# A change to a kernel

A Trainium2 kernel in Tile. Each change is traced through the code before it is run; then its result is given, and at the end why.

## The inputs

From the reference program:

~~~python
D_MODEL = 1024
BATCH = 1
SEQ = 512
DEPTH = 1
MIX_WIDTH = D_MODEL
NSA_WIDTH = MIX_WIDTH // 2
NSA_HEAD_DIM = 64
NSA_HEADS = NSA_WIDTH // NSA_HEAD_DIM
NSA_KV_HEADS = 2
NSA_GROUP = NSA_HEADS // NSA_KV_HEADS
NSA_KV_WIDTH = NSA_KV_HEADS * NSA_HEAD_DIM
CMP_STRIDE = 16
CMP_BLOCK = 2 * CMP_STRIDE
CMP_HIDDEN = 4 * NSA_HEAD_DIM
SEL_BLOCK = 64
N_SELECT = 16
WINDOW = 512
Q_BLOCK = 128
FORCED_SCORE = 1.0e4
MLSTM_WIDTH = MIX_WIDTH - NSA_WIDTH
MLSTM_HEADS = 4
MLSTM_V_DIM = MLSTM_WIDTH // MLSTM_HEADS
MLSTM_QK_DIM = MLSTM_V_DIM // 2
MLSTM_QK_WIDTH = MLSTM_HEADS * MLSTM_QK_DIM
MLSTM_CHUNK = 64
CONV_WIDTH = 4
REL_BUCKETS = 32
REL_MAX_DISTANCE = 128
MEM_TOKENS = 256
XATTN_HEADS = 4
XATTN_HEAD_DIM = D_MODEL // XATTN_HEADS
D_FF = -(-8 * D_MODEL // (3 * 256)) * 256
NORM_EPS = 1e-6
NEG_INF = -1.0e30
IN_WIDTH = sum(IN_SIZES)
IN_OFFSETS = tuple(int(o) for o in np.cumsum(IN_SIZES)[:-1])
kernel_name = 'hymba_nsa_mlstm_hybrid_layer'
~~~

The reference program's inputs, by name, type and shape:

~~~text
x: float32 [1, 512, 1024]
mem: float32 [1, 256, 1024]
rel_bias: float32 [8, 32]
mix_norm_pre: float32 [1, 1024]
w_in: float32 [1, 1024, 2848]
cmp_pos_k: float32 [1, 32, 64]
cmp_pos_v: float32 [1, 32, 64]
cmp_w1_k: float32 [1, 2048, 256]
cmp_w2_k: float32 [1, 256, 64]
cmp_w1_v: float32 [1, 2048, 256]
cmp_w2_v: float32 [1, 256, 64]
conv_w: float32 [1, 4, 512]
conv_b: float32 [1, 512]
mlstm_gate_bias: float32 [1, 2, 4]
mlstm_norm: float32 [1, 512]
w_out: float32 [1, 1024, 1024]
mix_norm_post: float32 [1, 1024]
xattn_norm_pre: float32 [1, 1024]
mem_norm: float32 [1, 1024]
w_xq: float32 [1, 1024, 1024]
w_xkv: float32 [1, 1024, 2048]
w_xo: float32 [1, 1024, 1024]
xattn_norm_post: float32 [1, 1024]
ffn_norm_pre: float32 [1, 1024]
w_gate_up: float32 [1, 1024, 5632]
w_down: float32 [1, 2816, 1024]
ffn_norm_post: float32 [1, 1024]
~~~

## The kernel

This version passes the check below. Parts that the changes do not touch are left out, as marked.

~~~python
import math
from contextlib import ExitStack
import concourse.bass as bass
import concourse.tile as tile
from concourse import mybir
from concourse._compat import with_exitstack
F32 = mybir.dt.float32
F32R = mybir.dt.float32r
AF = mybir.ActivationFunctionType
OP = mybir.AluOpType
AX = mybir.AxisListType
P = 128
S = 512
D = 1024
NT = S // P
KT = D // P
HD = 64
NH = 8
M = 256
FF = 2816
EPS = 1e-6
BIG = 1.0e30
DBG = None
# ... lines 24 to 40 left out
def hybrid_layer(ctx, tc, a, out):
    nc = tc.nc
    ENT = ctx.enter_context
    cst = ENT(tc.tile_pool(name="cst", bufs=1))
    rp = ENT(tc.tile_pool(name="rp", bufs=2))
    wp = ENT(tc.tile_pool(name="wp", bufs=4))
    tp = ENT(tc.tile_pool(name="tp", bufs=6))
    sl = ENT(tc.tile_pool(name="sl", bufs=6))
    gp = ENT(tc.tile_pool(name="gp", bufs=42))
    sm = ENT(tc.tile_pool(name="sm", bufs=1))
    dr = ENT(tc.tile_pool(name="dr", bufs=1, space=bass.MemoryType.DRAM))
    psum = tc.tile_pool(name="psA", bufs=1, space=bass.MemoryType.PSUM, reuse_waits="tile")
    ps = psum.__enter__()
    late = [False]
    BUFS = {"sc": 3, "tr": 2, "pv": 1, "d": 2}
    x, mem = a["x"][0], a["mem"][0]
    def dbg(name, ap):
        if DBG is not None:
            DBG(nc, name, ap)
    def bank(tag, name=None):
        if late[0]:
            return ps.tile([P, 512], F32, tag="b", name=name or "bk_" + tag, bufs=8)
        return ps.tile([P, 512], F32, tag=tag, name=name or "bk_" + tag, bufs=BUFS[tag])
    def slot(shape, dt=F32, name="slot"):
        return sl.tile(shape, dt, tag="S", name=name)
    def gran(shape=(P, 512), dt=F32, name="gran"):
        return gp.tile(list(shape), dt, tag="G", name=name)
    def w4(shape, dt=F32, name="w4"):
        return wp.tile(shape, dt, tag="W", name=name)
    def x4(shape, dt=F32, name="x4"):
        return tp.tile(shape, dt, tag="T", name=name)
    def rawt(shape, name="raw"):
        return rp.tile(shape, F32, tag="raw", name=name)
    def small(shape, name, bufs=2):
        return sm.tile(shape, F32, tag=name, name=name, bufs=bufs)
    def split(hi, lo, src, eng=None, scale=None):
        if scale is None:
            nc.scalar.activation(hi, src, AF.Copy)
            (eng or nc.vector).tensor_tensor(lo, src, hi.bitcast(F32), op=OP.subtract)
        else:
            nc.scalar.activation(hi, src, AF.Copy, scale=scale)
            nc.vector.scalar_tensor_tensor(lo, src, scale, hi.bitcast(F32), op0=OP.mult, op1=OP.subtract)
    def kview(w):
        return w.rearrange("(k p) c -> p k c", p=P)
    w_in = a["w_in"][0]
    wv = kview(w_in)
    cc = cst.tile([P, 257], F32, name="cc")
    nc.scalar.dma_start(cc[:, 0:128], a["consts"][:, 0:128])
    ident, cmask, rowmask = cc[:, 0:128], cc[:, 128:256], cc[:, 256:257]
    mhalf = cst.tile([P, 8], F32, name="mhalf")
    nc.vector.memset(mhalf, -0.5)
    def gain_bc(ap):
        g = [gran(name="gain") for _ in range(2)]
        for n in range(2):
            nc.scalar.dma_start(g[n], ap[:, 512 * n:512 * n + 512].to_broadcast([P, 512]))
        return g
    class Big:
        def __init__(self, name="hT"):
            self.h = [slot([P, 4, 512], F32R, name=name + "h") for _ in range(2)]
            self.l = [slot([P, 4, 512], F32R, name=name + "l") for _ in range(2)]
        def hi(self, k, c0=0, c1=512):
            return self.h[k // 4][:, k % 4, c0:c1]
        def lo(self, k, c0=0, c1=512):
            return self.l[k // 4][:, k % 4, c0:c1]
        def store(self, g, c0, c1, src):
            split(self.h[g][:, :, c0:c1], self.l[g][:, :, c0:c1], src)
    class Fine:
        def __init__(self, name, n=512):
            self.name, self.n, self.t = name, n, {}
        def get(self, k):
            if k not in self.t:
                if self.n == 512:
                    self.t[k] = tuple(gran((P, 512), F32R, name=self.name + q) for q in "hl")
                else:
                    g = gran((P, 2, self.n), F32R, name=self.name)
                    self.t[k] = (g[:, 0, :], g[:, 1, :])
            return self.t[k]
        def hi(self, k, c0=0, c1=None):
            return self.get(k)[0][:, c0:c1 or self.n]
        def lo(self, k, c0=0, c1=None):
            return self.get(k)[1][:, c0:c1 or self.n]
    def rstd_of(ss, n, scale=None):
        e = small([P, n], "rs_e", 4)
        if scale is None:
            nc.vector.tensor_scalar(e, ss, EPS, None, op0=OP.add)
        else:
            nc.vector.tensor_scalar(e, ss, scale, EPS, op0=OP.mult, op1=OP.add)
        r = small([P, n], "rs_r", 4)
        nc.gpsimd.tensor_tensor(r, e, mhalf[:, 0:n], op=OP.pow)
        return r
    def prenorm(xi, i, gain, H, tag="tr"):
        ss = small([P, 1], "ss", 4)
        xn = x4([P, D], name="xn")
        nc.scalar.activation(xn, xi, AF.Square, scale=1.0 / 32.0, accum_out=ss)
        r = rstd_of(ss, 1)
        for g in range(2):
            c = slice(512 * g, 512 * g + 512)
            nc.vector.scalar_tensor_tensor(xn[:, c], xi[:, c], r, gain[g], op0=OP.mult, op1=OP.mult)
            b = bank(tag, "bk_pn")
            for k in range(4):
                kk = 4 * g + k
                nc.tensor.transpose(b[:, 128 * k:128 * k + 128], xn[:, 128 * kk:128 * kk + 128], ident)
            b3 = b.rearrange("p (k t) -> p k t", k=4)
            H.store(g, 128 * i, 128 * i + 128, b3)
    def postnorm(srcs, gain, xi, xo, ss2=None):
        t = x4([P, D], name="pn")
        if ss2 is None:
            ss2 = small([P, 2], "ss2", 4)
            todo = (0, 1)
        else:
            todo = (1,)
        for n in todo:
            nc.scalar.activation(t[:, 512 * n:512 * n + 512], srcs[n], AF.Square, scale=1.0 / 32.0,
                                 accum_out=ss2[:, n:n + 1])
        ss = small([P, 1], "ss", 4)
        nc.vector.tensor_tensor(ss, ss2[:, 0:1], ss2[:, 1:2], op=OP.add)
        r = rstd_of(ss, 1)
        for n in range(2):
            c = slice(512 * n, 512 * n + 512)
            nc.vector.scalar_tensor_tensor(t[:, c], srcs[n], r, gain[n], op0=OP.mult, op1=OP.mult)
            nc.gpsimd.tensor_tensor(xo[:, c], t[:, c], xi[:, c], op=OP.add)
    def mm3(o, wh, wl, xh, xl, start, stop):
        nc.tensor.matmul(o, lhsT=wl, rhs=xh, start=start, stop=False)
        nc.tensor.matmul(o, lhsT=wh, rhs=xl, start=False, stop=False)
        nc.tensor.matmul(o, lhsT=wh, rhs=xh, start=False, stop=stop)
    def dense_T(*args, **kw):
        for _ in dense_tiles(*args, **kw):
            pass
    def dense_tiles(w, c0, nt, X, evac, n=512, tag="d", eng=None):
        raw = rawt([P, KT, 128 * nt])
        nc.sync.dma_start(raw, kview(w)[:, :, c0:c0 + 128 * nt])
        for j in range(nt):
            hi, lo = w4([P, KT, P], F32R, name="whi"), w4([P, KT, P], F32R, name="wlo")
            split(hi, lo, raw[:, :, 128 * j:128 * j + 128], eng)
            b = bank(tag, "bk_dT")
            for k in range(KT):
                mm3(b[:, 0:n], hi[:, k], lo[:, k], X.hi(k), X.lo(k), k == 0, k == KT - 1)
            evac(j, b)
            yield
    def dense_N(w, c0, X, nt, evac, tag="d"):
        banks = [bank(tag, "bk_dN") for _ in range(nt)]
        for g in range(2):
            raw = rawt([P, 4, 512])
            nc.sync.dma_start(raw, kview(w)[:, 4 * g:4 * g + 4, c0:c0 + 512])
            for q in range(2):
                hi, lo = w4([P, 2, 512], F32R, name="whi"), w4([P, 2, 512], F32R, name="wlo")
                split(hi, lo, raw[:, 2 * q:2 * q + 2, :])
                for i in range(nt):
                    for k in range(2):
                        kk = 4 * g + 2 * q + k
                        t = (128 * i, 128 * i + 128)
                        mm3(banks[i], X.hi(kk, *t), X.lo(kk, *t), hi[:, k], lo[:, k], kk == 0, kk == KT - 1)
        for i in range(nt):
            evac(i, banks[i])
    H = Big()
    g_row = gran((1, 2, 256), name="g_row")
    g_row2 = gran((1, 2, 256), name="g_row")
    ones = cst.tile([1, P], F32, name="ones")
    nc.vector.memset(ones, 1.0)
    g_in = []
    for n, g in enumerate((g_row, g_row2)):
        nc.scalar.dma_start(g.rearrange("o a b -> o (a b)"), a["mix_norm_pre"][:, 512 * n:512 * n + 512])
        b = bank("tr", "bk_g")
        nc.tensor.matmul(b, lhsT=ones, rhs=g.rearrange("o a b -> o (a b)"), start=True, stop=True)
        t = gran(name="gain")
        nc.vector.tensor_copy(t, b)
        g_in.append(t)
    gb = cst.tile([P, 8], F32, name="gb")
    nc.scalar.dma_start(gb, a["mlstm_gate_bias"][0].rearrange("(o i) h -> o (i h)", o=1).to_broadcast([P, 8]))
    gt_all = cst.tile([P, NT, 24], F32, name="gt_all")
    gl = cst.tile([P, NT, 8], F32, name="gl")
    vst = [gran((P, 4, P), F32R, name="vst") for _ in range(NT)]
    mvx = []
    wa, wm = [], []
    xin = [None] * NT
    def load_x(i):
        if i % 2 == 0:
            xin[i] = slot([P, 2, D], name="xin")
            xin[i + 1] = xin[i][:, 1, :]
            xin[i] = xin[i][:, 0, :]
        nc.sync.dma_start(xin[i], x[128 * i:128 * i + 128, :])
    def load_a(g):
        raw = rawt([P, 4, 288])
        k = slice(4 * g, 4 * g + 4)
        nc.sync.dma_start(raw[:, :, 0:128], wv[:, k, 896:1024])
        nc.sync.dma_start(raw[:, :, 128:280], wv[:, k, 1152:1304])
        nc.sync.dma_start(raw[:, :, 280:288], wv[:, k, 2328:2336])
        for k in range(4):
            hi, lo = gran((P, 288), F32R, name="wah"), gran((P, 288), F32R, name="wal")
            split(hi, lo, raw[:, k, :])
            wa.append((hi, lo))
    def load_m(g):
        raw = rawt([P, 4, 512])
        nc.sync.dma_start(raw, wv[:, 4 * g:4 * g + 4, 1816:2328])
        for k in range(4):
            hi, lo = gran((P, 512), F32R, name="wmh"), gran((P, 512), F32R, name="wml")
            split(hi, lo, raw[:, k, :])
            wm.append((hi, lo))
    load_x(0)
# ... lines 240 to 270 left out
    rbT = cst.tile([33, NH], F32, name="rbT")
# ... lines 272 to 275 left out
    for c0, c1 in ((0, 512), (512, 640)):
        b = bank("tr", "bk_rb")
        nc.tensor.matmul(b[0:8, 0:c1 - c0], lhsT=rbT, rhs=oh[:, c0:c1], start=True, stop=True)
        nc.scalar.activation(fb[:, c0:c1], b[0:8, 0:c1 - c0], AF.Copy)
    fd = dr.tile([P, NH, 640], F32, name="fd")
    nc.scalar.dma_start(fd.rearrange("p h y -> h p y"), fb.rearrange("h (o y) -> h o y", o=1).to_broadcast([NH, P, 640]))
    nB = {}
    def load_bias(h):
        nB[h] = gran(name="nB")
        nc.sync.dma_start(nB[h], bass.AP(tensor=fd.tensor, offset=fd.offset + 127 + 640 * h,
                                           ap=[[NH * 640 - 1, P], [1, 512]]))
    for h in range(4):
        load_bias(h)
    posT = {}
    for n in ("k", "v"):
        pt = small([16, P], "pt", 1)
        nc.scalar.dma_start(pt, a["cmp_pos_" + n][0].rearrange("(j r) d -> j (r d)", r=2))
        b = bank("tr", "bk_pos")
        nc.tensor.transpose(b[:, 0:16], pt, ident[0:16, 0:16])
        posT[n] = cst.tile([P, 16], F32, name="posT" + n)
        nc.vector.tensor_copy(posT[n], b[:, 0:16])
    Xb = {}
    def ev_kcvc(j, b):
        n = "kv"[j]
        Xb[n] = [gran((P, 8, 64), name="Xb") for _ in range(2)]
        for X in Xb[n]:
            nc.gpsimd.memset(X, 0.0)
        for kv in range(2):
            for r in range(2):
                full = b[64 * kv:64 * kv + 64, :].rearrange("p (b j r) -> p r j b", r=2, j=8)
                pt = posT[n][64 * r:64 * r + 64, :]
                for q in range(2):
                    nc.vector.tensor_tensor(Xb[n][q][64 * r:64 * r + 64, :, 32 * kv:32 * kv + 31],
                                            full[:, r, :, q:q + 31],
                                            pt[:, 8 * q:8 * q + 8].rearrange("p (j o) -> p j o", o=1).to_broadcast([64, 8, 31]),
                                            op=OP.add)
    def stack_k(src, A, B, s):
        nc.scalar.activation(A[0:64], src, AF.Copy, scale=s)
        nc.scalar.activation(A[64:128], src, AF.Copy, scale=s)
        for q in range(2):
            nc.vector.scalar_tensor_tensor(B[64 * q:64 * q + 64], src, s, A[64 * q:64 * q + 64].bitcast(F32),
                                           op0=OP.mult, op1=OP.subtract)
    def stack_q(b, dst, odd, scale):
        r0, r1 = (64, 0) if odd else (0, 64)
        src = b[r0:r0 + 64, :]
        nc.scalar.activation(dst[r0:r0 + 64], src, AF.Copy, scale=scale)
        nc.vector.scalar_tensor_tensor(dst[r1:r1 + 64], src, scale, dst[r0:r0 + 64].bitcast(F32),
                                       op0=OP.mult, op1=OP.subtract)
    kst = {}
    def ev_k(br):
        def f(j, b):
            for kv in range(2):
                A, B = gran((P, 512), F32R, name="kA"), gran((P, 512), F32R, name="kB")
                stack_k(b[64 * kv:64 * kv + 64, :], A, B, 1.0)
                kst[br, kv] = (A, B)
        return f
    qst = {}
    def ev_q(base):
        def f(j, b):
            for o in range(2):
                t = gran((P, 512), F32R, name="qst")
                stack_q(b, t, o, -0.125)
                qst[base + 2 * j + o] = t
        return f
    kcmp = cst.tile([P, 64], F32, name="kcmp")
    vz = cst.tile([P, 2, 4, 64], F32, name="vz")
    nc.gpsimd.memset(vz, 0.0)
    def compress(n):
        w1 = kview(a["cmp_w1_" + n][0])
        hb = [bank("d", "bk_hb") for _ in range(2)]
        for g in range(2):
            raw = rawt([P, 8, 256])
            nc.sync.dma_start(raw, w1[:, 8 * g:8 * g + 8, :])
            for k in range(8):
                kk = 8 * g + k
                for c in range(2):
                    nc.tensor.matmul(hb[c][:, 0:64], lhsT=raw[:, k, 128 * c:128 * c + 128], rhs=Xb[n][g][:, k, :],
                                     start=kk == 0, stop=kk == 15)
        hid = small([P, 2, 64], "hid", 1)
        th = small([P, 2, 64], "th", 1)
        for c in range(2):
            nc.scalar.activation(th[:, c, :], hb[c][:, 0:64], AF.Tanh, scale=0.5)
            nc.vector.scalar_tensor_tensor(hid[:, c, :], th[:, c, :], 1.0, hb[c][:, 0:64], op0=OP.add, op1=OP.mult)
        w2 = small([P, 2, 2, 64], "w2")
        for q in range(2 if n == "k" else 1):
            nc.scalar.dma_start(w2[:, :, q, :], a["cmp_w2_" + n][0].rearrange("(c p) d -> p c d", p=P))
        b = bank("d", "bk_cmp")
        if n == "k":
            for c in range(2):
                nc.tensor.matmul(b[:, 0:64], lhsT=w2[:, c].rearrange("p q d -> p (q d)"), rhs=hid[:, c, :],
                                 start=c == 0, stop=c == 1)
            nc.scalar.activation(kcmp, b[:, 0:64], AF.Copy, scale=0.5)
        else:
            hid4 = gran((P, 4, P), name="hid4")
            nc.vector.tensor_copy(hid4.rearrange("p v (g b) -> p v g b", g=4),
                                  hid.rearrange("p c (v o b) -> p (c v) o b", v=2, o=1).to_broadcast([P, 4, 4, 32]))
            for kv in range(2):
                for c in range(2):
                    nc.tensor.matmul(b[:, 64 * kv:64 * kv + 64], lhsT=hid4[:, 2 * c + kv, :],
                                     rhs=w2[:, c, 0, :], start=c == 0, stop=c == 1)
                for g in range(4):
                    nc.scalar.activation(vz[32 * g:32 * g + 32, kv, g, :], b[32 * g:32 * g + 32, 64 * kv:64 * kv + 64],
                                         AF.Copy, scale=0.5)
    dense_T(w_in, 512, 2, H, ev_kcvc)
# ... lines 380 to 390 left out
    nc.scalar.activation(e_, e_, AF.Exp, scale=-1.0)
# ... lines 392 to 402 left out
    for c, dst in ((0, ir), (4, lr)):
# ... lines 404 to 417 left out
    rd = dr.tile([4, 512], F32, name="rd")
    nc.scalar.dma_start(rd, rr)
    nc.vector.tensor_tensor(ir, ir, br_, op=OP.subtract)
    nc.scalar.activation(mr, mr, AF.Exp, scale=-1.0)
    idx = {}
    ub = cst.tile([P, 14, 4], F32, name="ub")
# ... lines 424 to 442 left out
    pcT = cst.tile([P, NT, P], F32, name="pcT")
    def compressed(kv, i):
        nv = 7 + 8 * i
        n = 4
        h0 = 4 * kv
        b = bank("sc", "bk_pc")
        b3 = b[:, 0:128].rearrange("p (h c) -> p h c", c=32)
        for h in range(n):
            nc.tensor.matmul(b3[:, h, :], lhsT=qst[h0 + h][:, 128 * i:128 * i + 128].bitcast(F32),
                             rhs=kcmp[:, 32 * kv:32 * kv + 32], start=True, stop=True)
        pc = small([P, n, 32], "pc")
        nc.gpsimd.memset(pc, 0.0)
        x0 = 384 - 128 * i + 31
        for h in range(n):
            nc.vector.tensor_tensor(pc[:, h, 0:nv], b3[:, h, 0:nv], nB[h0 + h][:, x0:x0 + 16 * (nv - 1) + 1:16], op=OP.add)
        mn = small([P, n, 1], "mn")
        v = pc[:, :, 0:nv]
        nc.vector.tensor_reduce(mn, v, axis=AX.X, op=OP.min)
        nc.vector.tensor_tensor(v, v, mn.to_broadcast([P, n, nv]), op=OP.subtract)
        nc.scalar.activation(v, v, AF.Exp, scale=-1.0)
        sc = small([P, n, 1], "sc")
        nc.vector.tensor_reduce(sc, v, axis=AX.X, op=OP.add)
        cf = small([P, n, 1], "cf")
        nc.vector.reciprocal(cf, sc)
        nc.vector.tensor_tensor(cf, cf, gates[:, i, h0:h0 + n, 0:1], op=OP.mult)
        if i == 0:
            nc.vector.tensor_scalar(cf, cf, rowmask, None, op0=OP.mult)
        nc.vector.tensor_tensor(v, v, cf.to_broadcast([P, n, nv]), op=OP.mult)
        b = bank("tr", "bk_pcT")
        nc.tensor.transpose(b[:, 0:128], pc.rearrange("p h c -> p (h c)"), ident)
        nc.scalar.activation(pcT[:, i], b[:, 0:128], AF.Copy)
    Y = Fine("yT")
    yr = {}
    def scores(kv, i, pr):
        n = 128 * (i + 1)
        nn = max(n, 256)
        sums = small([P, 2, 2], "sums", 3)
        pt = {}
        for br in range(2):
            for hh in range(2):
                h = 4 * kv + 2 * pr + hh
                b = bank("sc")
                for q in range(2):
                    nc.tensor.matmul(b[:, 0:nn], lhsT=qst[h][:, 128 * i:128 * i + 128], rhs=kst[br, kv][q][:, 0:nn],
                                     start=q == 0, stop=q == 1)
                s = gran(name="s")
                mx = small([P, 1], "mx", 6)
                nc.vector.tensor_tensor_reduce(out=s[:, 0:n], in0=b[:, 0:n], in1=nB[h][:, 384 - 128 * i:384 - 128 * i + n],
                                               scale=1.0, scalar=3.0e38, op0=OP.add, op1=OP.min, accum_out=mx)
                nc.scalar.activation(s[:, 0:n], s[:, 0:n], AF.Exp, bias=mx, scale=-1.0, accum_out=sums[:, br, hh:hh + 1])
                pt[br, hh] = s
        cf = small([P, 2, 2], "acf", 3)
        nc.vector.reciprocal(cf, sums)
        h0 = 4 * kv + 2 * pr
        nc.vector.tensor_tensor(cf, cf, gates[:, i, h0:h0 + 2, 1:3].rearrange("p h r -> p r h"), op=OP.mult)
        for br in range(2):
            for hh in range(2):
                s = pt[br, hh]
                c = cf[:, br, hh:hh + 1]
                if (br, hh) == (1, 0):
                    nc.scalar.activation(s[:, 0:n], s[:, 0:n], AF.Copy, scale=c)
                else:
                    eng = nc.gpsimd if (br, hh) == (1, 1) else nc.vector
                    eng.tensor_scalar(s[:, 0:n], s[:, 0:n], c, None, op0=OP.mult)
        return pt
    def values(kv, i, pr, pt):
        m = i + 1
        pTs = []
        rows = [(br, hh) for br in range(2) for hh in range(2)]
        per = {1: 2, 2: 2}.get(m, 1)
        for r0 in range(0, 4, per):
            br, hh = rows[r0]
            if hh == 0:
                pTs.append([x4([P, m, 2, P], F32R, name="pT" + q) for q in "hl"])
            b = bank("tr")
            for z in range(per):
                for j in range(m):
                    nc.tensor.transpose(b[:, 128 * (m * z + j):128 * (m * z + j) + 128],
                                        pt[br, hh + z][:, 128 * j:128 * j + 128], ident)
            b3 = b[:, 0:128 * m * per].rearrange("p (h j t) -> p j h t", h=per, j=m)
            split(*(t[:, :, hh:hh + per, :] for t in pTs[br]), b3)
        b = bank("pv")
        o = b[:, 0:256].rearrange("p (h t) -> p h t", h=2)
        mms = [(br, j, q) for br in range(2) for j in range(m) for q in range(2)]
        for br, j, q in mms:
            nc.tensor.matmul(o, lhsT=vst[j][:, 2 * br + kv, :], rhs=pTs[br][q][:, j],
                             start=(br, j, q) == mms[0], stop=(br, j, q) == mms[-1])
            if (br, j, q) == mms[0]:
                for hh in range(2):
                    nc.tensor.matmul(o[0:64, hh, :], lhsT=vz[:, kv, 2 * pr + hh, :], rhs=pcT[:, i, :],
                                     start=False, stop=False)
        t1 = small([64, 256], "t1")
        nc.scalar.activation(t1, b[64:128, 0:256], AF.Copy)
        kt = 2 * kv + pr
        if i == 0:
            yr[kt] = gran(name="yr")
        for hh in range(2):
            nc.vector.tensor_tensor(yr[kt][64 * hh:64 * hh + 64, 128 * i:128 * i + 128],
                                    b[0:64, 128 * hh:128 * hh + 128], t1[:, 128 * hh:128 * hh + 128], op=OP.add)
        if i == NT - 1:
            split(Y.hi(kt), Y.lo(kt), yr[kt], nc.gpsimd)
    cw = cst.tile([P, 4, 4], F32, name="cw")
    cb = cst.tile([P, 4], F32, name="cb")
    hn = cst.tile([P, 4], F32, name="hn")
# ... lines 547 to 552 left out
    zc, sg = {}, {}
    def ev_conv(base):
        def f(j, b):
            c = base + j
            u = gran(name="u")
            y = zc[c] = gran(name="zc")
            nc.scalar.activation(u, b, AF.Copy)
            nc.vector.tensor_scalar(y, u, cw[:, c, 3:4], cb[:, c:c + 1], op0=OP.mult, op1=OP.add)
            for w in range(3):
                d = 3 - w
                nc.vector.scalar_tensor_tensor(y[:, d:512], u[:, 0:512 - d], cw[:, c, w:w + 1], y[:, d:512],
                                               op0=OP.mult, op1=OP.add)
            nc.scalar.activation(u, y, AF.Tanh, scale=0.5)
            nc.vector.scalar_tensor_tensor(y, u, 1.0, y, op0=OP.add, op1=OP.mult)
        return f
    def ev_mo(base):
        def f(j, b):
            c = base + j
            sg[c] = gran(name="sg")
            nc.scalar.activation(sg[c], b, AF.Tanh, scale=0.5)
            nc.vector.tensor_scalar(sg[c], sg[c], 1.0, hn[:, c:c + 1], op0=OP.add, op1=OP.mult)
        return f
    class Mem:
        def __init__(self):
            self.t = [[gran((P, 2, M), F32R, name="mem" + q) for q in "hl"] for _ in range(4)]
        def hi(self, k, c0=0, c1=M):
            return self.t[k // 2][0][:, k % 2, c0:c1]
        def lo(self, k, c0=0, c1=M):
            return self.t[k // 2][1][:, k % 2, c0:c1]
        def store(self, g, c0, c1, src):
            for q in range(2):
                split(*(t[:, :, c0:c1] for t in self.t[2 * g + q]), src[:, 2 * q:2 * q + 2, :])
    w_xkv = a["w_xkv"][0]
    Kx = Fine("Kx", M)
    Vx = {}
    def ev_kx(base):
        def f(j, b):
            split(Kx.hi(base + j), Kx.lo(base + j), b[:, 0:M])
        return f
    def ev_vx(c):
        def f(i, b):
            Vx[i, c] = (gran((P, 512), F32R, name="Vh"), gran((P, 512), F32R, name="Vl"))
            split(*Vx[i, c], b)
        return f
    def mem_norm():
        g_mem = gain_bc(a["mem_norm"])
        G = Mem()
        mi = rawt([P, 2, D])
        nc.sync.dma_start(mi, mem.rearrange("(i p) c -> p i c", p=P))
        for i in range(2):
            prenorm(mi[:, i, :], i, g_mem, G)
        return G
    t0s, wid, offs = [0, 128, 256, 256], [512, 384, 256, 256], [0, 512, 896, 1152]
    def mlstm_scores(h):
        o = h % 2
        qm = gran((P, 512), F32R, name="qm")
        kA, kB = gran((P, 512), F32R, name="kmA"), gran((P, 512), F32R, name="kmB")
        stack_q(zc[h // 2], qm, o, 0.5)
        stack_k(zc[2 + h // 2][64 * o:64 * o + 64, :], kA, kB, 0.0625)
        rb = gran(name="rb")
        nc.scalar.dma_start(rb, rd[h:h + 1, :].to_broadcast([P, 512]))
        dg = gran((P, NT, P), name="dg")
        nc.gpsimd.tensor_tensor(dg, rb.rearrange("p (i t) -> p i t", i=NT),
                                cmask.rearrange("p (o t) -> p o t", o=1).to_broadcast([P, NT, P]), op=OP.add)
        sh, so = slot([P, 1408], F32R, name="sh"), slot([P, 1408], F32R, name="so")
        for j in range(NT):
            b = bank("sc", "bk_ms")
            n = wid[j]
            for q in range(2):
                nc.tensor.matmul(b[:, 0:n], lhsT=(kA, kB)[q][:, 128 * j:128 * j + 128], rhs=qm[:, t0s[j]:512],
                                 start=q == 0, stop=q == 1)
            W = gran(name="W")
            if j == 3:
                nc.gpsimd.memset(W[:, 0:128], 0.0)
            for i in range(j, NT):
                src = dg[:, j, :] if i == j else rb[:, 128 * i:128 * i + 128]
                c = 128 * i - t0s[j]
                nc.scalar.activation(W[:, c:c + 128], src, AF.Exp, bias=ub[:, idx[i, j], h:h + 1])
            nc.vector.tensor_tensor(W[:, 0:n], W[:, 0:n], b[:, 0:n], op=OP.mult)
            c = slice(offs[j], offs[j] + n)
            split(sh[:, c], so[:, c], W[:, 0:n], nc.gpsimd)
        return sh, so
    def mlstm_out(h, sT):
        hnat = gran((P, NT, P), name="hnat")
        ss = small([P, NT], "mss")
        for i in range(NT):
            b = bank("pv" if i % 2 else "tr", "bk_mn")
            for j in range(i + 1):
                c = offs[j] + 128 * i - t0s[j]
                for q in range(2):
                    nc.tensor.matmul(b[:, 0:258], lhsT=sT[q][:, c:c + 128], rhs=mvx[j // 2][:, j % 2, h, :],
                                     start=j == 0 and q == 0, stop=j == i and q == 1)
            dn = small([P, 1], "dn", 4)
# ... lines 646 to 648 left out
            t1 = small([P, P], "mt1")
            nc.scalar.activation(t1, b[:, 128:256], AF.Copy, scale=dn)
            nc.vector.scalar_tensor_tensor(hnat[:, i, :], b[:, 0:128], dn, t1, op0=OP.mult, op1=OP.add)
            nc.scalar.activation(t1, hnat[:, i, :], AF.Square, accum_out=ss[:, i:i + 1])
        r = rstd_of(ss, NT, 1.0 / 128.0)
        b = bank("tr", "bk_mt")
        for i in range(NT):
            nc.vector.tensor_scalar(hnat[:, i, :], hnat[:, i, :], r[:, i:i + 1], None, op0=OP.mult)
            nc.tensor.transpose(b[:, 128 * i:128 * i + 128], hnat[:, i, :], ident)
        ym = gran(name="ym")
        nc.vector.tensor_tensor(ym, b, sg[h], op=OP.mult)
        split(Y.hi(4 + h), Y.lo(4 + h), ym, nc.gpsimd)
    def rest():
        pool = nc.gpsimd
        yield from dense_tiles(w_in, 1304, 2, H, ev_conv(0), eng=pool)
        yield from dense_tiles(w_in, 1560, 2, H, ev_conv(2), eng=pool)
        yield from dense_tiles(w_in, 256, 2, H, ev_q(4), eng=pool)
        yield from dense_tiles(w_in, 2336, 2, H, ev_mo(0), eng=pool)
        yield from dense_tiles(w_in, 2336 + 256, 2, H, ev_mo(2), eng=pool)
        prev = None
        for h in range(4):
            sT = mlstm_scores(h)
            yield
            if prev:
                mlstm_out(*prev)
                yield
            prev = (h, sT)
        mlstm_out(*prev)
    more = rest()
    units = [(kv, i, pr) for kv in range(2) for i in range(NT) for pr in range(2)]
    prev = None
    for n, u in enumerate(units):
        if u[2] == 0:
            compressed(u[0], u[1])
        if n == 6:
            for h in range(4, NH):
                load_bias(h)
        pt = scores(*u)
        if prev:
            values(*prev[0], prev[1])
        prev = (u, pt)
        next(more, None)
    values(*prev[0], prev[1])
    for _ in more:
        pass
    G = mem_norm()
    psum.__exit__(None, None, None)
    ps = ENT(tc.tile_pool(name="psB", bufs=8, space=bass.MemoryType.PSUM, reuse_waits="tile"))
    late[0] = True
    g_post = gain_bc(a["mix_norm_post"])
    g_pre = gain_bc(a["xattn_norm_pre"])
    x1 = [slot([P, 2, D], name="x1") for _ in range(2)]
    for i in range(2):
        nc.scalar.dma_start(x1[i], x[256 * i:256 * i + 256, :].rearrange("(i p) c -> p i c", p=P))
    def res(i):
        return x1[i // 2][:, i % 2, :]
    w_out = a["w_out"][0]
    first = {}
    def ev_first(i, b):
        t = gran(name="yo")
        ss2 = small([P, 2], "ss2", 4)
        nc.scalar.activation(t, b, AF.Square, scale=1.0 / 32.0, accum_out=ss2[:, 0:1])
        nc.scalar.activation(t, b, AF.Copy)
        first[i] = (t, ss2)
    H2 = Big()
    def ev_second(i, b):
        t, ss2 = first[i]
        postnorm([t, b], g_post, res(i), res(i), ss2)
        prenorm(res(i), i, g_pre, H2)
    dense_N(w_out, 0, Y, NT, ev_first)
    dense_N(w_out, 512, Y, NT, ev_second)
    for c in range(2):
        dense_N(w_xkv, D + 512 * c, G, 2, ev_vx(c))
    for c in range(4):
        dense_T(w_xkv, 256 * c, 2, G, ev_kx(2 * c), n=M)
    Qx, Ox = Fine("Qx"), Fine("Ox")
    def ev_qx(base):
        def f(j, b):
            split(Qx.hi(base + j), Qx.lo(base + j), b, scale=-0.0625)
        return f
    def xhead(h):
        pT = [x4([P, 2, 512], F32R, name="xpT" + q) for q in "hl"]
        for i2 in range(2):
            b = bank("sc", "bk_xs")
            for z in range(2):
                t = (256 * i2 + 128 * z, 256 * i2 + 128 * z + 128)
                o = b[:, 256 * z:256 * z + 256]
                for d in range(2):
                    mm3(o, Qx.hi(2 * h + d, *t), Qx.lo(2 * h + d, *t), Kx.hi(2 * h + d), Kx.lo(2 * h + d), d == 0, d == 1)
            mn = small([P, 2], "xmn", 3)
            nc.vector.tensor_reduce(mn, b.rearrange("p (z m) -> p z m", z=2), axis=AX.X, op=OP.min)
            s = gran((P, 2, M), name="xs")
            su = small([P, 2], "xsu", 3)
            for z in range(2):
                nc.scalar.activation(s[:, z, :], b[:, 256 * z:256 * z + 256], AF.Exp, bias=mn[:, z:z + 1], scale=-1.0,
                                     accum_out=su[:, z:z + 1])
            rc = small([P, 2], "xrc", 3)
            nc.vector.reciprocal(rc, su)
            b = bank("tr", "bk_xt")
            for z in range(2):
                nc.vector.tensor_scalar(s[:, z, :], s[:, z, :], rc[:, z:z + 1], None, op0=OP.mult)
                for mt in range(2):
                    c = 256 * mt + 128 * z
                    nc.tensor.transpose(b[:, c:c + 128], s[:, z, 128 * mt:128 * mt + 128], ident)
            b3 = b.rearrange("p (m t) -> p m t", m=2)
            split(*(t[:, :, 256 * i2:256 * i2 + 256] for t in pT), b3)
        for d in range(2):
            b = bank("pv", "bk_xo")
            for mt in range(2):
                c = 256 * h + 128 * d
                vh, vl = (v[:, c % 512:c % 512 + 128] for v in Vx[mt, c // 512])
                mm3(b, vh, vl, pT[0][:, mt], pT[1][:, mt], mt == 0, mt == 1)
            split(Ox.hi(2 * h + d), Ox.lo(2 * h + d), b)
    w_xq = a["w_xq"][0]
    for h in range(4):
        dense_T(w_xq, 256 * h, 2, H2, ev_qx(2 * h))
        xhead(h)
    g_post2 = gain_bc(a["xattn_norm_post"])
    g_pre2 = gain_bc(a["ffn_norm_pre"])
    w_xo = a["w_xo"][0]
    H3 = Big()
    def ev_second2(i, b):
        t, ss2 = first[i]
        postnorm([t, b], g_post2, res(i), res(i), ss2)
        prenorm(res(i), i, g_pre2, H3)
    dense_N(w_xo, 0, Ox, NT, ev_first)
    dense_N(w_xo, 512, Ox, NT, ev_second2)
    NF = FF // P
    Gf = Fine("gT")
    for k in range(2):
        gs = x4([P, 2, 512], F32R, name="gT")
        Gf.t[NF - 2 + k] = (gs[:, 0, :], gs[:, 1, :])
    w_gu = a["w_gate_up"][0]
    for f in range(NF // 2):
        sil = {}
        def kg(j, b):
            sil[j] = gran(name="sil")
            nc.scalar.activation(sil[j], b, AF.Silu)
        def ku(j, b):
            t = sil[j]
            nc.vector.tensor_tensor(t, t, b, op=OP.mult)
            k = 2 * f + j
            split(Gf.hi(k), Gf.lo(k), t, nc.gpsimd)
        dense_T(w_gu, 256 * f, 2, H3, kg)
        dense_T(w_gu, FF + 256 * f, 2, H3, ku)
    g_post3 = gain_bc(a["ffn_norm_post"])
    wd = kview(a["w_down"][0])
    bk = [[bank("b", "bk_ff") for _ in range(2)] for _ in range(NT)]
    LAST = 2
    tail = []
    for g in range(NF // 2):
        raw = rawt([P, 2, D])
# ... lines 801 to 822 left out
_INS = ['x', 'mem', 'rel_bias', 'mix_norm_pre', 'w_in', 'cmp_pos_k', 'cmp_pos_v', 'cmp_w1_k', 'cmp_w2_k', 'cmp_w1_v',
        'cmp_w2_v', 'conv_w', 'conv_b', 'mlstm_gate_bias', 'mlstm_norm', 'w_out', 'mix_norm_post', 'xattn_norm_pre',
        'mem_norm', 'w_xq', 'w_xkv', 'w_xo', 'xattn_norm_post', 'ffn_norm_pre', 'w_gate_up', 'w_down', 'ffn_norm_post']
def build(inputs):
    import numpy as np
    import concourse.bacc as bacc
    nc = bacc.Bacc("TRN2", target_bir_lowering=False, num_devices=1)
    arrays, args = {}, {}
    for name in _INS + ["consts"]:
        v = np.ascontiguousarray(inputs[name] if name != "consts" else host_constants())
        arrays[f"in_{name}_dram"] = v
        args[name] = nc.dram_tensor(f"in_{name}_dram", v.shape, mybir.dt.from_np(v.dtype), kind="ExternalInput").ap()
    o = nc.dram_tensor("out_0_dram", (1, S, D), F32, kind="ExternalOutput").ap()
    with tile.TileContext(nc, schedule_with_timeline_sim=True) as tc:
        hybrid_layer(tc, args, o)
    return nc, arrays
def kernel(**inputs):
    from concourse.bass_utils import run_bass_kernel_spmd
    nc, arrays = build(inputs)
    r = run_bass_kernel_spmd(nc, [arrays], core_ids=[0])
    return r.results[0]["out_0_dram"]
~~~

## The check

Each version is built for the chip and then run in the instruction-level simulator with its race detector on. The run must end, and the outputs must be finite and agree with the reference within bounds. A version can fail by a data race, a semaphore race, a deadlock, NaN or inf, wrong values, a read of memory that it has not written, or a refusal by the build. The simulator fills memory that was never written with NaN and refuses most reads of bytes that still belong to an earlier tile. Tile gives a tile its slot at its first write; tiles of one tag take their slots in the order in which the code first writes them, while other ready work may be reordered; a deadlock over slots is found when the kernel is built.

## Change 1, to the kernel above

~~~diff
--- before.py
+++ after.py
@@ -44,27 +44,29 @@
     cst = ENT(tc.tile_pool(name="cst", bufs=1))
     rp = ENT(tc.tile_pool(name="rp", bufs=2))
     wp = ENT(tc.tile_pool(name="wp", bufs=4))
-    tp = ENT(tc.tile_pool(name="tp", bufs=6))
+    tp = ENT(tc.tile_pool(name="tp", bufs=4))
     sl = ENT(tc.tile_pool(name="sl", bufs=6))
-    gp = ENT(tc.tile_pool(name="gp", bufs=42))
+    yp = ENT(tc.tile_pool(name="yp", bufs=16))
+    gp = ENT(tc.tile_pool(name="gp", bufs=24))
     sm = ENT(tc.tile_pool(name="sm", bufs=1))
     dr = ENT(tc.tile_pool(name="dr", bufs=1, space=bass.MemoryType.DRAM))
     psum = tc.tile_pool(name="psA", bufs=1, space=bass.MemoryType.PSUM, reuse_waits="tile")
     ps = psum.__enter__()
-    late = [False]
     BUFS = {"sc": 3, "tr": 2, "pv": 1, "d": 2}
     x, mem = a["x"][0], a["mem"][0]
     def dbg(name, ap):
         if DBG is not None:
             DBG(nc, name, ap)
     def bank(tag, name=None):
-        if late[0]:
-            return ps.tile([P, 512], F32, tag="b", name=name or "bk_" + tag, bufs=8)
         return ps.tile([P, 512], F32, tag=tag, name=name or "bk_" + tag, bufs=BUFS[tag])
     def slot(shape, dt=F32, name="slot"):
         return sl.tile(shape, dt, tag="S", name=name)
     def gran(shape=(P, 512), dt=F32, name="gran"):
         return gp.tile(list(shape), dt, tag="G", name=name)
+    def ygran(shape=(P, 512), dt=F32, name="y"):
+        return yp.tile(list(shape), dt, tag="Y", name=name)
+    def sgran(shape=(P, 512), dt=F32, name="s"):
+        return gp.tile(list(shape), dt, tag="s", name=name, bufs=7)
     def w4(shape, dt=F32, name="w4"):
         return wp.tile(shape, dt, tag="W", name=name)
     def x4(shape, dt=F32, name="x4"):
@@ -90,7 +92,7 @@
     mhalf = cst.tile([P, 8], F32, name="mhalf")
     nc.vector.memset(mhalf, -0.5)
     def gain_bc(ap):
-        g = [gran(name="gain") for _ in range(2)]
+        g = [sgran(name="gain") for _ in range(2)]
         for n in range(2):
             nc.scalar.dma_start(g[n], ap[:, 512 * n:512 * n + 512].to_broadcast([P, 512]))
         return g
@@ -105,12 +107,12 @@
         def store(self, g, c0, c1, src):
             split(self.h[g][:, :, c0:c1], self.l[g][:, :, c0:c1], src)
     class Fine:
-        def __init__(self, name, n=512):
-            self.name, self.n, self.t = name, n, {}
+        def __init__(self, name, n=512, take=None):
+            self.name, self.n, self.t, self.take = name, n, {}, take or gran
         def get(self, k):
             if k not in self.t:
                 if self.n == 512:
-                    self.t[k] = tuple(gran((P, 512), F32R, name=self.name + q) for q in "hl")
+                    self.t[k] = tuple(self.take((P, 512), F32R, name=self.name + q) for q in "hl")
                 else:
                     g = gran((P, 2, self.n), F32R, name=self.name)
                     self.t[k] = (g[:, 0, :], g[:, 1, :])
@@ -193,8 +195,8 @@
         for i in range(nt):
             evac(i, banks[i])
     H = Big()
-    g_row = gran((1, 2, 256), name="g_row")
-    g_row2 = gran((1, 2, 256), name="g_row")
+    g_row = sgran((1, 2, 256), name="g_row")
+    g_row2 = sgran((1, 2, 256), name="g_row")
     ones = cst.tile([1, P], F32, name="ones")
     nc.vector.memset(ones, 1.0)
     g_in = []
@@ -202,7 +204,7 @@
         nc.scalar.dma_start(g.rearrange("o a b -> o (a b)"), a["mix_norm_pre"][:, 512 * n:512 * n + 512])
         b = bank("tr", "bk_g")
         nc.tensor.matmul(b, lhsT=ones, rhs=g.rearrange("o a b -> o (a b)"), start=True, stop=True)
-        t = gran(name="gain")
+        t = sgran(name="gain")
         nc.vector.tensor_copy(t, b)
         g_in.append(t)
     gb = cst.tile([P, 8], F32, name="gb")
@@ -233,7 +235,7 @@
         raw = rawt([P, 4, 512])
         nc.sync.dma_start(raw, wv[:, 4 * g:4 * g + 4, 1816:2328])
         for k in range(4):
-            hi, lo = gran((P, 512), F32R, name="wmh"), gran((P, 512), F32R, name="wml")
+            hi, lo = ygran((P, 512), F32R, name="wmh"), ygran((P, 512), F32R, name="wml")
             split(hi, lo, raw[:, k, :])
             wm.append((hi, lo))
     load_x(0)
@@ -281,7 +283,7 @@
     nc.scalar.dma_start(fd.rearrange("p h y -> h p y"), fb.rearrange("h (o y) -> h o y", o=1).to_broadcast([NH, P, 640]))
     nB = {}
     def load_bias(h):
-        nB[h] = gran(name="nB")
+        nB[h] = ygran(name="nB")
         nc.sync.dma_start(nB[h], bass.AP(tensor=fd.tensor, offset=fd.offset + 127 + 640 * h,
                                            ap=[[NH * 640 - 1, P], [1, 512]]))
     for h in range(4):
@@ -309,40 +311,41 @@
                                             full[:, r, :, q:q + 31],
                                             pt[:, 8 * q:8 * q + 8].rearrange("p (j o) -> p j o", o=1).to_broadcast([64, 8, 31]),
                                             op=OP.add)
-    def stack_k(src, A, B, s):
-        nc.scalar.activation(A[0:64], src, AF.Copy, scale=s)
-        nc.scalar.activation(A[64:128], src, AF.Copy, scale=s)
-        for q in range(2):
-            nc.vector.scalar_tensor_tensor(B[64 * q:64 * q + 64], src, s, A[64 * q:64 * q + 64].bitcast(F32),
-                                           op0=OP.mult, op1=OP.subtract)
-    def stack_q(b, dst, odd, scale):
-        r0, r1 = (64, 0) if odd else (0, 64)
-        src = b[r0:r0 + 64, :]
-        nc.scalar.activation(dst[r0:r0 + 64], src, AF.Copy, scale=scale)
-        nc.vector.scalar_tensor_tensor(dst[r1:r1 + 64], src, scale, dst[r0:r0 + 64].bitcast(F32),
+    def dup(A, src, s=1.0):
+        for r in (0, 64):
+            nc.scalar.activation(A[r:r + 64], src, AF.Copy, scale=s)
+    def stack_q(src, dst, hi, scale):
+        lo = 64 - hi
+        nc.scalar.activation(dst[hi:hi + 64], src, AF.Copy, scale=scale)
+        nc.vector.scalar_tensor_tensor(dst[lo:lo + 64], src, scale, dst[hi:hi + 64].bitcast(F32),
                                        op0=OP.mult, op1=OP.subtract)
     kst = {}
     def ev_k(br):
         def f(j, b):
+            A = [ygran((P, 512), F32R, name="kA") for kv in range(2)]
+            B = ygran((P, 512), F32R, name="kB")
             for kv in range(2):
-                A, B = gran((P, 512), F32R, name="kA"), gran((P, 512), F32R, name="kB")
-                stack_k(b[64 * kv:64 * kv + 64, :], A, B, 1.0)
-                kst[br, kv] = (A, B)
+                dup(A[kv], b[64 * kv:64 * kv + 64, :])
+            for kv in range(2):
+                r = slice(64 * kv, 64 * kv + 64)
+                nc.vector.tensor_tensor(B[r], b[r, :], A[kv][r].bitcast(F32), op=OP.subtract)
+            kst[br] = (A, B)
         return f
     qst = {}
     def ev_q(base):
         def f(j, b):
             for o in range(2):
                 t = gran((P, 512), F32R, name="qst")
-                stack_q(b, t, o, -0.125)
-                qst[base + 2 * j + o] = t
+                h = base + 2 * j + o
+                stack_q(b[64 * o:64 * o + 64, :], t, 64 * (h // 4), -0.125)
+                qst[h] = t
         return f
     kcmp = cst.tile([P, 64], F32, name="kcmp")
     vz = cst.tile([P, 2, 4, 64], F32, name="vz")
     nc.gpsimd.memset(vz, 0.0)
     def compress(n):
         w1 = kview(a["cmp_w1_" + n][0])
-        hb = [bank("d", "bk_hb") for _ in range(2)]
+        hb = [bank("tr", "bk_hb") for _ in range(2)]
         for g in range(2):
             raw = rawt([P, 8, 256])
             nc.sync.dma_start(raw, w1[:, 8 * g:8 * g + 8, :])
@@ -359,7 +362,7 @@
         w2 = small([P, 2, 2, 64], "w2")
         for q in range(2 if n == "k" else 1):
             nc.scalar.dma_start(w2[:, :, q, :], a["cmp_w2_" + n][0].rearrange("(c p) d -> p c d", p=P))
-        b = bank("d", "bk_cmp")
+        b = bank("pv", "bk_cmp")
         if n == "k":
             for c in range(2):
                 nc.tensor.matmul(b[:, 0:64], lhsT=w2[:, c].rearrange("p q d -> p (q d)"), rhs=hid[:, c, :],
@@ -471,7 +474,7 @@
         b = bank("tr", "bk_pcT")
         nc.tensor.transpose(b[:, 0:128], pc.rearrange("p h c -> p (h c)"), ident)
         nc.scalar.activation(pcT[:, i], b[:, 0:128], AF.Copy)
-    Y = Fine("yT")
+    Y = Fine("yT", take=ygran)
     yr = {}
     def scores(kv, i, pr):
         n = 128 * (i + 1)
@@ -482,10 +485,12 @@
             for hh in range(2):
                 h = 4 * kv + 2 * pr + hh
                 b = bank("sc")
-                for q in range(2):
-                    nc.tensor.matmul(b[:, 0:nn], lhsT=qst[h][:, 128 * i:128 * i + 128], rhs=kst[br, kv][q][:, 0:nn],
-                                     start=q == 0, stop=q == 1)
-                s = gran(name="s")
+                t = slice(128 * i, 128 * i + 128)
+                r = slice(64 * kv, 64 * kv + 64)
+                A, B = kst[br]
+                nc.tensor.matmul(b[:, 0:nn], lhsT=qst[h][:, t], rhs=A[kv][:, 0:nn], start=True, stop=False)
+                nc.tensor.matmul(b[:, 0:nn], lhsT=qst[h][r, t], rhs=B[r, 0:nn], start=False, stop=True)
+                s = sgran()
                 mx = small([P, 1], "mx", 6)
                 nc.vector.tensor_tensor_reduce(out=s[:, 0:n], in0=b[:, 0:n], in1=nB[h][:, 384 - 128 * i:384 - 128 * i + n],
                                                scale=1.0, scalar=3.0e38, op0=OP.add, op1=OP.min, accum_out=mx)
@@ -603,12 +608,18 @@
             prenorm(mi[:, i, :], i, g_mem, G)
         return G
     t0s, wid, offs = [0, 128, 256, 256], [512, 384, 256, 256], [0, 512, 896, 1152]
+    km = {}
     def mlstm_scores(h):
         o = h % 2
         qm = gran((P, 512), F32R, name="qm")
-        kA, kB = gran((P, 512), F32R, name="kmA"), gran((P, 512), F32R, name="kmB")
-        stack_q(zc[h // 2], qm, o, 0.5)
-        stack_k(zc[2 + h // 2][64 * o:64 * o + 64, :], kA, kB, 0.0625)
+        r = slice(64 * o, 64 * o + 64)
+        kA = gran((P, 512), F32R, name="kmA")
+        stack_q(zc[h // 2][r], qm, 64 * o, 0.5)
+        dup(kA, zc[2 + h // 2][r], 0.0625)
+        if o == 0:
+            km["B"] = gran((P, 512), F32R, name="kmB")
+        kB = km["B"]
+        nc.vector.scalar_tensor_tensor(kB[r], zc[2 + h // 2][r], 0.0625, kA[r].bitcast(F32), op0=OP.mult, op1=OP.subtract)
         rb = gran(name="rb")
         nc.scalar.dma_start(rb, rd[h:h + 1, :].to_broadcast([P, 512]))
         dg = gran((P, NT, P), name="dg")
@@ -618,9 +629,9 @@
         for j in range(NT):
             b = bank("sc", "bk_ms")
             n = wid[j]
-            for q in range(2):
-                nc.tensor.matmul(b[:, 0:n], lhsT=(kA, kB)[q][:, 128 * j:128 * j + 128], rhs=qm[:, t0s[j]:512],
-                                 start=q == 0, stop=q == 1)
+            c = slice(128 * j, 128 * j + 128)
+            nc.tensor.matmul(b[:, 0:n], lhsT=kA[:, c], rhs=qm[:, t0s[j]:512], start=True, stop=False)
+            nc.tensor.matmul(b[:, 0:n], lhsT=kB[r, c], rhs=qm[r, t0s[j]:512], start=False, stop=True)
             W = gran(name="W")
             if j == 3:
                 nc.gpsimd.memset(W[:, 0:128], 0.0)
@@ -636,7 +647,7 @@
         hnat = gran((P, NT, P), name="hnat")
         ss = small([P, NT], "mss")
         for i in range(NT):
-            b = bank("pv" if i % 2 else "tr", "bk_mn")
+            b = bank("tr", "bk_mn")
             for j in range(i + 1):
                 c = offs[j] + 128 * i - t0s[j]
                 for q in range(2):
@@ -651,7 +662,7 @@
             nc.vector.scalar_tensor_tensor(hnat[:, i, :], b[:, 0:128], dn, t1, op0=OP.mult, op1=OP.add)
             nc.scalar.activation(t1, hnat[:, i, :], AF.Square, accum_out=ss[:, i:i + 1])
         r = rstd_of(ss, NT, 1.0 / 128.0)
-        b = bank("tr", "bk_mt")
+        b = bank("pv", "bk_mt")
         for i in range(NT):
             nc.vector.tensor_scalar(hnat[:, i, :], hnat[:, i, :], r[:, i:i + 1], None, op0=OP.mult)
             nc.tensor.transpose(b[:, 128 * i:128 * i + 128], hnat[:, i, :], ident)
@@ -661,8 +672,8 @@
     def rest():
         pool = nc.gpsimd
         yield from dense_tiles(w_in, 1304, 2, H, ev_conv(0), eng=pool)
+        yield from dense_tiles(w_in, 256, 2, H, ev_q(4), eng=pool)
         yield from dense_tiles(w_in, 1560, 2, H, ev_conv(2), eng=pool)
-        yield from dense_tiles(w_in, 256, 2, H, ev_q(4), eng=pool)
         yield from dense_tiles(w_in, 2336, 2, H, ev_mo(0), eng=pool)
         yield from dense_tiles(w_in, 2336 + 256, 2, H, ev_mo(2), eng=pool)
         prev = None
@@ -677,24 +688,34 @@
     more = rest()
     units = [(kv, i, pr) for kv in range(2) for i in range(NT) for pr in range(2)]
     prev = None
+    done = 0
     for n, u in enumerate(units):
         if u[2] == 0:
             compressed(u[0], u[1])
-        if n == 6:
+        if n == 7:
             for h in range(4, NH):
                 load_bias(h)
         pt = scores(*u)
         if prev:
             values(*prev[0], prev[1])
         prev = (u, pt)
-        next(more, None)
+        if 10 * (n + 1) // 15 > done and done < 10:
+            done += 1
+            next(more, None)
     values(*prev[0], prev[1])
+    for _ in range(10 - done):
+        next(more)
+    G = mem_norm()
+    kx = (t for c in range(4) for t in dense_tiles(w_xkv, 256 * c, 2, G, ev_kx(2 * c), n=M))
     for _ in more:
+        next(kx, None)
+    for _ in kx:
         pass
-    G = mem_norm()
     psum.__exit__(None, None, None)
-    ps = ENT(tc.tile_pool(name="psB", bufs=8, space=bass.MemoryType.PSUM, reuse_waits="tile"))
-    late[0] = True
+    psum = tc.tile_pool(name="psB", bufs=1, space=bass.MemoryType.PSUM, reuse_waits="tile")
+    ps = psum.__enter__()
+    BUFS.clear()
+    BUFS.update({"b": 4, "tr": 2, "d": 2})
     g_post = gain_bc(a["mix_norm_post"])
     g_pre = gain_bc(a["xattn_norm_pre"])
     x1 = [slot([P, 2, D], name="x1") for _ in range(2)]
@@ -705,7 +726,7 @@
     w_out = a["w_out"][0]
     first = {}
     def ev_first(i, b):
-        t = gran(name="yo")
+        t = sgran(name="yo")
         ss2 = small([P, 2], "ss2", 4)
         nc.scalar.activation(t, b, AF.Square, scale=1.0 / 32.0, accum_out=ss2[:, 0:1])
         nc.scalar.activation(t, b, AF.Copy)
@@ -715,13 +736,11 @@
         t, ss2 = first[i]
         postnorm([t, b], g_post, res(i), res(i), ss2)
         prenorm(res(i), i, g_pre, H2)
-    dense_N(w_out, 0, Y, NT, ev_first)
-    dense_N(w_out, 512, Y, NT, ev_second)
+    dense_N(w_out, 0, Y, NT, ev_first, "b")
+    dense_N(w_out, 512, Y, NT, ev_second, "b")
     for c in range(2):
         dense_N(w_xkv, D + 512 * c, G, 2, ev_vx(c))
-    for c in range(4):
-        dense_T(w_xkv, 256 * c, 2, G, ev_kx(2 * c), n=M)
-    Qx, Ox = Fine("Qx"), Fine("Ox")
+    Qx, Ox = Fine("Qx", take=ygran), Fine("Ox", take=ygran)
     def ev_qx(base):
         def f(j, b):
             split(Qx.hi(base + j), Qx.lo(base + j), b, scale=-0.0625)
@@ -729,7 +748,7 @@
     def xhead(h):
         pT = [x4([P, 2, 512], F32R, name="xpT" + q) for q in "hl"]
         for i2 in range(2):
-            b = bank("sc", "bk_xs")
+            b = bank("b", "bk_xs")
             for z in range(2):
                 t = (256 * i2 + 128 * z, 256 * i2 + 128 * z + 128)
                 o = b[:, 256 * z:256 * z + 256]
@@ -737,7 +756,7 @@
                     mm3(o, Qx.hi(2 * h + d, *t), Qx.lo(2 * h + d, *t), Kx.hi(2 * h + d), Kx.lo(2 * h + d), d == 0, d == 1)
             mn = small([P, 2], "xmn", 3)
             nc.vector.tensor_reduce(mn, b.rearrange("p (z m) -> p z m", z=2), axis=AX.X, op=OP.min)
-            s = gran((P, 2, M), name="xs")
+            s = sgran((P, 2, M), name="xs")
             su = small([P, 2], "xsu", 3)
             for z in range(2):
                 nc.scalar.activation(s[:, z, :], b[:, 256 * z:256 * z + 256], AF.Exp, bias=mn[:, z:z + 1], scale=-1.0,
@@ -753,7 +772,7 @@
             b3 = b.rearrange("p (m t) -> p m t", m=2)
             split(*(t[:, :, 256 * i2:256 * i2 + 256] for t in pT), b3)
         for d in range(2):
-            b = bank("pv", "bk_xo")
+            b = bank("b", "bk_xo")
             for mt in range(2):
                 c = 256 * h + 128 * d
                 vh, vl = (v[:, c % 512:c % 512 + 128] for v in Vx[mt, c // 512])
@@ -771,10 +790,12 @@
         t, ss2 = first[i]
         postnorm([t, b], g_post2, res(i), res(i), ss2)
         prenorm(res(i), i, g_pre2, H3)
-    dense_N(w_xo, 0, Ox, NT, ev_first)
-    dense_N(w_xo, 512, Ox, NT, ev_second2)
+    dense_N(w_xo, 0, Ox, NT, ev_first, "b")
+    dense_N(w_xo, 512, Ox, NT, ev_second2, "b")
     NF = FF // P
     Gf = Fine("gT")
+    for k in range(8):
+        Gf.t[k] = tuple(ygran((P, 512), F32R, name="gT" + q) for q in "hl")
     for k in range(2):
         gs = x4([P, 2, 512], F32R, name="gT")
         Gf.t[NF - 2 + k] = (gs[:, 0, :], gs[:, 1, :])
@@ -782,18 +803,21 @@
     for f in range(NF // 2):
         sil = {}
         def kg(j, b):
-            sil[j] = gran(name="sil")
+            sil[j] = sgran(name="sil")
             nc.scalar.activation(sil[j], b, AF.Silu)
         def ku(j, b):
             t = sil[j]
             nc.vector.tensor_tensor(t, t, b, op=OP.mult)
             k = 2 * f + j
             split(Gf.hi(k), Gf.lo(k), t, nc.gpsimd)
-        dense_T(w_gu, 256 * f, 2, H3, kg)
-        dense_T(w_gu, FF + 256 * f, 2, H3, ku)
+        dense_T(w_gu, 256 * f, 2, H3, kg, tag="b")
+        dense_T(w_gu, FF + 256 * f, 2, H3, ku, tag="b")
     g_post3 = gain_bc(a["ffn_norm_post"])
     wd = kview(a["w_down"][0])
-    bk = [[bank("b", "bk_ff") for _ in range(2)] for _ in range(NT)]
+    psum.__exit__(None, None, None)
+    ps = ENT(tc.tile_pool(name="psC", bufs=1, space=bass.MemoryType.PSUM, reuse_waits="tile"))
+    BUFS["f"] = 8
+    bk = [[bank("f", "bk_ff") for _ in range(2)] for _ in range(NT)]
     LAST = 2
     tail = []
     for g in range(NF // 2):
~~~

### Trace

1. The hunks, in the diff's order.
- Pools: `tp` 6→4, new `yp` with 16 slots, `gp` tag G 42→24, new tag `s` in `gp` with `bufs=7`; `late` is removed.
- `gain_bc`, `g_row` and the first gains move to tag `s`. `Fine` gains `take`.
- `wm`, `nB`, `kA`, `kB`, Y, Qx and Ox move to tag Y.
- `dup`, `stack_q`, `ev_k`, `ev_q`, `scores` and `mlstm_scores` share one B tile for two heads and use 64-row second matmuls.
- `compress` and `mlstm_out` take other bank tags.
- `rest` is reordered, and units are paced by `10 * (n + 1) // 15`. The Kx projection moves into psA.
- psB has `{"b": 4, "tr": 2, "d": 2}`, and psC has `"f": 8`.
- `yo`, `xs` and `sil` move to tag `s`. Gf takes 16 Y tiles for k below 8.

2. SBUF space. A granule is 2 KiB: 24+7+16 = 47 against 42 is +10 KiB. `tp` loses two 4 KiB slots, −8 KiB. The net is +2 KiB. By the printed tiles the large pools are 16+16+16+48+32+62 = 190 KiB, 194560 bytes. Printed `sm` tiles come to about 9248 bytes and printed `cst` tiles to about 7008, so about 210816 in all, against about 208 KiB. Some tiles are allocated in lines left out, so the total cannot be formed; no refusal follows from printed lines.

3. Do the shared operands still give q·k? For h=5, `64 * (h // 4)` is 64, so q-hi sits in rows 64:128 and q-lo in 0:64. `A[kv]` holds k-hi in both halves, so the first matmul gives k-hi·(q-hi + q-lo). `B[r, 0:nn]` with r = 64:128 holds k-lo of kv 1 against q-hi. For h=0, hi = 0 and r = 0:64 agree. The dropped term is lo·hi's remainder only, as intended: lo·lo. Both operands of the 64-row matmul start at the same partition, 0 or 64, which the Trainium skill allows as a row position. The product is right.

4. Does `km["B"]` read unwritten rows? h=0 writes rows 0:64 and reads `kB[r, c]` with the same r; h=1 writes and reads 64:128. The two SBUF inputs of the new `scalar_tensor_tensor`, `zc[...][r]` and `kA[r]`, start in one quadrant. Closed by `r` being shared.

5. Tag Y, in first-write order. 16 `wm`; their readers lie in lines left out. Then nB0–3 (4) and kA/kA/kB twice (6) make 10. At n=7, nB4–7 make 14; `values` of unit 6 adds Y0's pair, 16. nB0–3 end with `scores` of n=7, so Y1 has room. At the end Y holds 8×2 = 16 after nB and kst are finished. Qx and Ox: heads 0 and 1 take 16; head 2 reuses Qx of heads 0 and 1; head 3's Qx takes Qx2's four slots, and Ox3 takes Qx3's after its scores. No cycle.

6. Tag `s` in attention. Unit n writes 4 `s` tiles while unit n−1's 4 await `values`, so 8 are wanted with 7 slots. Does the eighth wait on itself? The release of the previous four needs only `values(*prev[0], prev[1])`: transposes into `tr`, `split` into `x4`, reads of `vst` and `pcT`. None reads the new unit's `s`. Other ready work may pass the blocked `tensor_tensor_reduce`, so this wait clears.

7. Tag `s` after psB opens. First writes in code order: `g_post` (2, by DMA), `g_pre` (2, by DMA), then `ev_first` for i = 0..3, one `yo` each. Demand is 2+2+4 = 8 against `bufs=7`. When is each released?
- `g_post[n]` is read by `postnorm([t, b], g_post, ...)` in every `ev_second`.
- `g_pre` is read by `prenorm(res(i), i, g_pre, H2)` in every `ev_second`.
- `yo` i is read as `srcs[0]` in `ev_second(i)`.

   So the first seven slots are g_post, g_pre, yo0, yo1, yo2. yo3 needs `ev_second(0)` to finish at the earliest. Tag order forbids letting yo3 go before `g_pre`.

8. Can `ev_second(0)` run before yo3 is written? It needs bank 0 of the second `dense_N(w_out, 512, Y, NT, ev_second, "b")` complete through kk=7. Tag `b` has 4 banks. The first `dense_N` holds all four; banks 0, 1 and 2 are released by `ev_first(0..2)`. Bank 3 is read by `nc.scalar.activation(t, b, AF.Square, ...)`, whose output is yo3, so it stays held. The second call therefore gets three banks, for i = 0, 1, 2, and its i = 3 matmuls cannot start.

9. Could reordering let bank 0 finish anyway, skipping i = 3? Each (g, q) step creates `whi` and `wlo` through `w4`, two of the 4 slots in `wp`. Step (0,0) takes two and step (0,1) takes two. All four are read by `mm3(banks[i], ...)` for i = 3, which is blocked, so none is released. Step (1,0) needs two more W tiles and gets none, so kk = 4..7 never reach bank 0, and `stop` at `kk == KT - 1` is never issued.

10. The cycle: yo3 waits for a tag `s` slot, whose earliest release is yo0 in `ev_second(0)`; that waits for bank 0's kk=4..7; those wait for W slots; those wait for the i=3 matmuls; those wait for the fourth `b` bank; that waits for `ev_first(3)`, which writes yo3. Could another slot of tag `s` be free? The seven are counted in full, and earlier tenants (g_mem, `s`) only add to the demand. Before the change `yo` and gains came from 42 granules and eight PSUM banks were in one tag, so the second call could have its four banks. The edit removes both margins.

11. Does the same arise again? `g_post2`, `g_pre2` and four `yo` in the w_xo stage also make 8 with the same 4 `b` banks, so it would recur.

12. Remaining places. PSUM: psA 3+2+1+2 = 8 banks, psB 4+2+2 = 8, psC 8. `xhead` uses `b` and `tr`, and `dense_N` for Vx uses two `d`; every tag used in printed psB code is in `BUFS`. Gf: k 8..19 is 24 granules, exactly the G slots, with `sil` in `s`. The final loop's lines are left out.

13. Weighing. The step 7–10 cycle follows from printed counts alone and no ordering of ready work escapes it, since tag order fixes who gets the seven slots. The space question in step 2 stays open but small. The forecast is a slot deadlock, found when the kernel is built.

Verdict before the run: it deadlocks (chance of passing: 4 in 100).

### Result

The version deadlocked.

~~~text
DeadlockException: Deadlock detected!
Tile yo_3803 (needed by I-3805, InstActivation from kernel.py::731) is waiting for a slot of tag 's' of pool 'gp' (bufs=7); all of that tag's slots are held by gain_3655, gain_3656, gain_3659, gain_3660, yo_3791, yo_3795, yo_3799.
Tile whi_3871 (needed by I-3873, InstActivation from kernel.py::80) is waiting for a slot of tag 'W' of pool 'wp' (bufs=4); all of that tag's slots are held by whi_3813, whi_3841, wlo_3814, wlo_3842.
Tile raw_4103 (needed by I-4104, InstDMACopy from kernel.py::186) is waiting for a slot of tag 'raw' (without tag= or offset=, a tile's tag is its name) of pool 'rp' (bufs=2); all of that tag's slots are held by raw_3869, raw_4069.
Tile bk_dN_3810 (needed by I-3835, InstMatmult from kernel.py::165) is waiting for a slot of tag 'b' of pool 'psB' (bufs=4); all of that tag's slots are held by bk_dN_3674, bk_dN_3807, bk_dN_3808, bk_dN_3809.
If the tiles on a line above must be live at the same time, raise bufs= for their tag or give some of them another tag.
  line 865, in kernel: nc, arrays = build(inputs)
  line 860, in build: with tile.TileContext(nc, schedule_with_timeline_sim=True) as tc:
~~~

## Trying a fix

Steps 7 to 10 found this, and step 11 its repeat. The message matches: yo_3803 is yo3, the four gain tiles with yo_3791, yo_3795 and yo_3799 fill tag 's'; bk_dN_3810 is the blocked fourth bank, whi_3871 the W tile of step (1,0). Giving `yo` tag G mends both stages.

~~~diff
--- before.py
+++ after.py
@@ -727,5 +727,5 @@
     first = {}
     def ev_first(i, b):
-        t = sgran(name="yo")
+        t = gran(name="yo")
         ss2 = small([P, 2], "ss2", 4)
         nc.scalar.activation(t, b, AF.Square, scale=1.0 / 32.0, accum_out=ss2[:, 0:1])
~~~

Tag 's' then holds only four gains here. Tag G holds Mem 8, Kx 8 and `yo` 4, 20 of 24; the 8 `Vx` tiles fill it once `ev_second`, which needs no Vx, frees `yo`. The w_xo stage has Kx 8, Vx 8 and `yo` 4. No space is added. The later FFN tiles and the tail in left-out lines never passed slot allocation, and numerics are untested, so some doubt remains. Chance of passing: 79 in 100.

The patched version passed the check.

The run confirms that no slot ring, space refusal or wrong value is left; the patched version was not run on a chip. The patch cures the fault for the check, and takes back the change's move of `yo` to tag `s`. The four `Vx` tiles of the second `c` now fit in tag G only once `yo` or Mem slots free. Both stages call `ev_first`, so no other place needs mending.

## Why change 1 failed

The deciding rule comes from the check's text: a tile takes its slot at its first write, in code order within a tag. That a slot is held until its tile's last access is how Tile releases tiles. Before the change, 42 granules in one tag and eight late PSUM banks in one tag let the fourth `yo` be written and the second `dense_N` have its four banks.

On a chip. The build stops while the instructions are being ordered, so no program exists and nothing reaches a chip.

The trace in hindsight. The forecast was right; steps 7 to 10 decided it. Step 3 is false in "The dropped term is lo·hi's remainder only": the two matmuls give hi·hi, hi·lo and lo·hi, and only lo·lo is dropped, as its own next words say. These recounted numbers hold: 47 granules against 42, 194560 bytes of large pools by the printed tiles, 8 banks in each PSUM pool. Step 2's doubt over space is settled by the patched version, which builds with the same pools. Step 11's repeat is gone too, since the w_xo stage uses the same `ev_first`. Steps 2 and 5 touched left-out lines without resting the verdict on them.

To carry over. When tiles move to a smaller tag, or the PSUM banks of a tag are cut, count what lives across consecutive calls that share them, as the two `dense_N` calls do here: an evacuation that needs a slot released only by the next call's evacuation also holds the bank which that call needs.
